# A change to a kernel

A Trainium2 kernel in raw Bass. Each change is traced through the code before it is run; then its result is given, and at the end why.

## The inputs

From the reference program:

~~~python
D_MODEL = 1024
BATCH = 1
SEQ = 1024
DEPTH = 2
DEC_BATCH = 8
DEC_SEQ = 4
PAST_LEN = 8192
PAGE_SIZE = 128
N_MIXERS = 2
BRANCH = D_MODEL
HEAD_DIM = 128
N_HEADS = BRANCH // HEAD_DIM
HEAD_DK = HEAD_DIM
HEAD_DV = HEAD_DIM
CONV_W = 3
HGRN_CHUNK = 64
N_CONV_LAYERS = (DEPTH + 1) // 2
N_HGRN_LAYERS = DEPTH // 2
RMS_EPS = 1e-6
LOG_F_FLOOR = -20.0
kernel_name = "hybrid_shortconv_hgrn2_decode_step"
_drawn_inputs = setup_inputs
def setup_inputs(seed: int = 0) -> dict:
    key = jax.random.key(seed)
    ks = jax.random.split(key, 11)
    E = BRANCH
    return {
        "x_prompt": jax.random.normal(ks[0], (BATCH, SEQ, D_MODEL), jnp.float32),
        "x_sample": jax.random.normal(ks[1], (DEC_BATCH, DEC_SEQ, D_MODEL), jnp.float32),
        "state_conv": jax.random.normal(ks[2], (N_CONV_LAYERS, DEC_BATCH, CONV_W - 1, E), jnp.float32),
        "state_hgrn": 0.5 * jax.random.normal(ks[3], (N_HGRN_LAYERS, DEC_BATCH, N_HEADS, HEAD_DK, HEAD_DV), jnp.float32),
        "norm_pre": 1.0 + 0.05 * jax.random.normal(ks[4], (DEPTH, D_MODEL), jnp.float32),
        "w_in": jax.random.normal(ks[5], (DEPTH, D_MODEL, 4 * E), jnp.float32) * D_MODEL ** -0.5,
        "conv_w": jax.random.normal(ks[6], (N_CONV_LAYERS, CONV_W, E), jnp.float32) * CONV_W ** -0.5,
        "hgrn_lb_logits": 0.5 * jax.random.normal(ks[7], (N_HGRN_LAYERS, E), jnp.float32),
        "hgrn_onorm": 1.0 + 0.05 * jax.random.normal(ks[8], (N_HGRN_LAYERS, HEAD_DV), jnp.float32),
        "w_out": jax.random.normal(ks[9], (DEPTH, E, D_MODEL), jnp.float32) * E ** -0.5,
        "norm_post": 1.0 + 0.05 * jax.random.normal(ks[10], (DEPTH, D_MODEL), jnp.float32),
    }
def setup_inputs(seed=0):
    import zlib
    import numpy as np
    out = dict(_drawn_inputs(seed))
    spreads = {}
    factors = {}
    for name, (base, spread) in spreads.items():
        noise = np.random.default_rng([zlib.crc32(name.encode()), seed]).standard_normal(out[name].shape)
        drawn = base * np.exp(spread * noise) if base else spread * noise
        out[name] = __import__('jax').numpy.asarray(drawn.astype(out[name].dtype))
    for name, factor in factors.items():
        out[name] = (out[name] * factor).astype(out[name].dtype)
    return out
~~~

## The kernel

This version passes the check below. Parts that the changes do not touch are left out, as marked.

~~~python
from contextlib import ExitStack
import concourse.bass as bass
from concourse import mybir
F32 = mybir.dt.float32
F32R = mybir.dt.float32r
U8 = mybir.dt.uint8
ALU = mybir.AluOpType
ACT = mybir.ActivationFunctionType
AX = mybir.AxisListType
P = 128
D = 1024
KT = D // P
NP = 1024
NB, NS = 8, 4
NSAMP = NB * NS
T = NP + NSAMP
CH = T // 3
NCH = 3
CK = NP // P
EPS = 1e-6
F_FLOOR = 2.061153622438558e-09
QSCALE = float(P) ** -0.5
B4 = 4
LEVELS = (4, 8, 16, 32, 64)
# ... lines 25 to 27 left out
HT, QT = T // 2, T // 4
# ... lines 29 to 33 left out
class Events:
    def __init__(self, sem, names):
        self.sem, self.names = sem, list(names)
        self.index = {n: k for k, n in enumerate(self.names)}
        self.cursor = 0
    def now(self, name):
        assert self.names[self.cursor % len(self.names)] == name, (name, self.names[self.cursor % len(self.names)])
        self.cursor += 1
        return self.sem
    def many(self, *names):
        for n in names:
            self.now(n)
        return self.sem, len(names)
    def at(self, round_, name):
        return round_ * len(self.names) + self.index[name] + 1
def build(nc, x_prompt, x_sample, state_conv, state_hgrn, norm_pre, w_in, conv_w, lb_logits, onorm,
          w_out, norm_post, y_prompt, y_sample, conv_p, conv_s, hgrn_p, hgrn_s):
    ctx = ExitStack()
    with ctx:
        def sb(name, shape, dt=F32):
            return ctx.enter_context(nc.sbuf_tensor(name, shape, dt))
        def sem(name):
            return ctx.enter_context(nc.semaphore(name))
# ... lines 57 to 63 left out
        arena = sb("arena", [P, ARENA])
# ... lines 65 to 158 left out
        r_am = pl.take(CK * P)
        r_kt = pl.take((CK + 1) * P)
        r_K = pl.take(T)
        r_Q, r_f, r_q, r_kr, r_vr, r_g = [pl.take(T) for _ in range(6)]
# ... lines 163 to 174 left out
        lbh = sb("lbh", [P, 2])
        r_o = r_kr
        r_sq = r_Q
# ... lines 178 to 182 left out
        o_t = rows_at(5 * D + 224 + T)
        o_g = rows_at(8 * T + 64)
        o_tr = [rows_at(8 * T + 64 + (1 + i) * D) for i in range(2)]
        assert 8 * T + 64 + 3 * D <= ARENA
        def o_part(i, half):
            rows = (wraw[:, 0].rearrange("p k c -> p (k c)"), wraw[:, 1].rearrange("p k c -> p (k c)"), r_q, r_vr)[i]
            return rows[:, half * HALF:(half + 1) * HALF]
        bank = [ctx.enter_context(nc.psum_tensor(f"bank{i}", [P, 512], F32)) for i in range(8)]
        x1_dram = nc.dram_tensor("x1_scratch", (T, D), F32, kind="Internal").ap()
        h1_dram = nc.dram_tensor("h1_scratch", (P, KT, T), F32, kind="Internal").ap()
        o_dram = nc.dram_tensor("o_scratch", (KT - 2, P, T), F32, kind="Internal").ap()
# ... lines 194 to 199 left out
        pool_ev = Events(sem("pool_ev"), ["id0", "id"] + [f"m{m}{s}" for m in MASKED for s in "abc"]
                         + [f"b{g}{s}" for g in range(3) for s in "abc"] + ["d0", "d1", "d2", "qb0"])
        S_AN = Events(sem("start_act_norm"), ["sq", "sd"])
        S_AT = Events(sem("start_act_split"), ["hi"])
        S_DN = Events(sem("start_dve_norm"), ["rs", "xn"])
        S_DT = Events(sem("start_dve_split"), ["ta", "tb"])
        S_LO = Events(sem("start_dve_lo"), ["lo"])
        T_DVE = Events(sem("sums_dve"), ["t1", "t3", "l5", "l7", "t2", "t4", "l6", "l4"])
        T_ACT = Events(sem("sums_act"), ["h5", "h7", "h6", "h4"])
        S_PE = Events(sem("start_pe"), ["ta", "tb"])
        eps_set = sem("eps_set")
        K_PE, K_DVE, K_ACT = sem("const_pe"), sem("const_dve"), sem("const_act")
        F_DVE = Events(sem("first_dve"), ["st", "cw", "a0", "a1", "a2", "last", "o"])
        W_HI = Events(sem("block_hi"), PRODUCTS)
        W_LO = Events(sem("block_lo"), ["s3", "s1", "m1", "m2", "s2", "s4", "m6", "m7", "m5", "m4", "m3"])
        M_PE = Events(sem("block_product"), [f"{m}{q}" for m in PRODUCTS for q in range(2)])
        C_ACT = Events(sem("conv_act"), [f"{s}{side}{q}" for side in "ab" for s in ("m1", "u2", "m7") for q in range(2)]
                       + ["g1", "g0"])
        PAIR = [f"c{x}{{}}{q}" for x in ("11", "22", "21") for q in range(2)]
        C_DVE = Events(sem("conv_dve"), [n.format("a") for n in PAIR] + ["u0", "u10", "u11", "st", "cw", "a0", "a1", "a2", "last"]
                       + [n.format("b") for n in PAIR[0:2]] + ["acc0"] + [n.format("b") for n in PAIR[2:]])
        O_DVE = Events(sem("conv_out_dve"), ["acc10", "acc11", "o"])
# ... lines 222 to 224 left out
        A_PO = Events(sem("out_act"), ["s0", "s1", "sd1", "sq", "sd2"])
        V_PO = Events(sem("out_dve"), ["t0", "ms", "t1", "rs", "x1", "rs2", "xn"])
        P_TR = Events(sem("turn_pe"), ["ta", "tb"])
        V_TR = Events(sem("turn_dve"), ["ga", "gb", "lo"])
        A_TR = Events(sem("turn_act"), ["hi"])
        A_P2 = Events(sem("out2_act"), ["s0", "s1", "sd1"])
        V_P2 = Events(sem("out2_dve"), ["t0", "ms", "t1", "rs", "x"])
        first_half_x = sem("first_half_x")
        V_Y = Events(sem("out2_sum"), ["y0", "y1"])
        PR = Events(sem("rec_pe"), ["vt", "dg", "L4", "kst", "L8", "os", "L16", "us", "L32", "L64",
# ... lines 235 to 241 stand in the diff
        H_ACT = Events(sem("pair_act"), [f"{w}{q}" for q in QUARTER for w in ("m1", "u2", "m7", "u4", "x")])
        H_DVE = Events(sem("pair_dve"), [f"{w}{q}" for q in QUARTER for w in ("c11", "c22", "c21")])
        H_HI = Events(sem("pair_hi"), PRODUCTS)
# ... lines 245 to 251 stand in the diff
        lb_set = sem("lb_set")
# ... lines 253 to 259 stand in the diff
        g_in = sem("norm_post_in")
        xr_in = [sem(f"residual_in{i}") for i in range(3)]
        stored = [sem(f"rows_stored{i}") for i in range(3)]
        cout = sem("conv_out")
        NW1 = 4
# ... lines 265 to 273 left out
        def wsrc(w, col):
            return w[:, bass.ds(col, P)].rearrange("(k p) c -> p k c", p=P)
        def emptied(n):
            return n + 1
        def bank_use(n):
# ... lines 279 to 285 stand in the diff
        def raw_in(p, slot):
            return 16 * p + (368, 352)[slot]
        SPLIT_OUT = {4: (1, 2), 5: (3,), 6: (4,), 7: (5,), 8: (6, 7)}
        def rows_of(i):
            return P if i < CK else NSAMP
# ... lines 291 to 293 left out
        def _(sp):
# ... lines 295 to 318 left out
            def load_pair(n, side, first=False):
                p = 2 * n + side
                for slot, t in ((0, 1 + 2 * side), (1, 2 * side)):
# ... lines 322 to 324 left out
                    else:
                        sp.wait_ge(W_LO.sem, W_LO.at(p - 1, ("m4", "m3")[slot]))
# ... lines 327 to 342 left out
            for k in range(KT):
                if k < 2:
                    sp.wait_ge(W_LO.sem, W_LO.at(LASTP, ("m4", "m3")[k]))
# ... lines 346 to 386 left out
            def load_tiles(n, side):
                p = 2 * n + side
                for slot, col in ((0, (ZC, FC + P)[side]), (1, (QC + P, VC + P)[side])):
                    src = wsrc(w_in[1], n * P + col)
                    sp.wait_ge(H_LO.sem, H_LO.at(p - 1, ("m4", "m3")[slot]))
# ... lines 392 to 396 left out
            def load_head(h):
                sp.dma_start(o_back[:, (2 * h + 1) * T:(2 * h + 2) * T], o_dram[h]).then_inc(o_in[h], 16)
            for k in range(KT):
                if k == 0:
                    sp.wait_ge(H_LO.sem, H_LO.at(LASTH, "m4"))
                    load_w(NW3, wrows(w_out[1], O_SEQ[0]), 0, None, False)
                    sp.wait_ge(H_LO.sem, H_LO.at(LASTH, "m3"))
# ... lines 404 to 490 left out
        def _(pe):
# ... lines 492 to 526 left out
            def first_group(g):
# ... lines 528 to 533 left out
                cols = slice(q % 2 * QT, (q % 2 + 1) * QT)
# ... lines 535 to 559 left out
            def pair_products(j, side, first=False):
# ... lines 561 to 589 left out
                block_product(p, "m6", X, False, lambda q: pe.wait_ge(C_ACT.sem, C_ACT.at(j - 1, f"m1{s}{q}")))
                block_product(p, "m7", Z_BANKS, True, z_free)
                block_product(p, "m5", X, False, lambda q: pe.wait_ge(C_ACT.sem, C_ACT.at(j - 1, f"u2{s}{q}")))
                if first and side == 0:
                    pe.wait_ge(T_DVE.sem, T_DVE.at(0, "l4"))
                block_product(p, "m4", Z_BANKS, False, lambda q: pe.wait_ge(C_ACT.sem, C_ACT.at(j - 1, f"m7{s}{q}")))
                block_product(p, "m3", X, False, lambda q: pe.wait_ge(C_DVE.sem, C_DVE.at(j - 1, f"c22{s}{q}")))
# ... lines 597 to 601 left out
            pe.wait_ge(C_DVE.sem, C_DVE.at(KT - 2, "last"))
# ... lines 603 to 666 left out
            def level(h, m):
# ... lines 668 to 678 left out
                mm.then_inc(PR.now(f"L{m}"), 1)
# ... lines 680 to 685 left out
            def rec(h, s, last):
# ... lines 687 to 695 left out
                    nc.tensor.transpose(bank[7][0:STK, 128:256], r_vt[:, CK * P:CK * P + STK], ident[:, :]).then_inc(PR.now("vt"), 1)
# ... lines 697 to 708 left out
                elif s == 5:
                    pe.wait_ge(VR.sem, VR.at(h, "w4"))
                    level(h, 8)
                    pe.wait_ge(AR.sem, AR.at(h, "kts"))
# ... lines 713 to 719 left out
                    mm.then_inc(PR.now("os"), 1)
                elif s == 6:
                    pe.wait_ge(VR.sem, VR.at(h, "w8"))
                    level(h, 16)
                    pe.wait_ge(AR.sem, AR.at(h, "vt"))
# ... lines 725 to 727 left out
                    mm.then_inc(PR.now("us"), 1)
                elif s == MID:
                    pe.wait_ge(VR.sem, VR.at(h, "w16"))
                    level(h, 32)
                elif s == 7:
                    pe.wait_ge(VR.sem, VR.at(h, "w32"))
                    level(h, 64)
                elif s == 8:
                    pe.wait_ge(VR.sem, VR.at(h, "w64"))
                    for c in range(CK):
                        mm = nc.tensor.transpose(bank[5 + c // 4][:, tokens(c % 4)], r_K[:, tokens(c)], ident[:, :])
                    mm.then_inc(PR.now("kt"), 1)
                elif s == 9:
                    pe.wait_ge(AR.sem, AR.at(h, "kt"))
# ... lines 742 to 744 left out
                    mm.then_inc(PR.now("u"), 1)
                elif s == 10:
                    pe.wait_ge(VR.sem, VR.at(h, f"s{CK - 1}"))
                    for c in range(CK):
                        dst = bank[3 + c // 4][:, tokens(c % 4)]
# ... lines 750 to 752 left out
                        if c % 4 == 3:
                            mm.then_inc(PR.now(f"o{c // 4}"), 1)
            def pair_quarter(j, g, last, first=False):
# ... lines 756 to 799 left out
                pe.wait_ge(H_ACT.sem, H_ACT.at(p, f"m7{q}"))
# ... lines 801 to 836 left out
            def last_z(name, q):
                cols = slice(q * QT, (q + 1) * QT)
# ... lines 839 to 855 left out
            pe.wait_ge(Z_ACT.sem, Z_ACT.at(0, "a0"))
# ... lines 857 to 862 left out
            pe.wait_ge(Z_ACT.sem, Z_ACT.at(0, "a1"))
# ... lines 864 to 895 left out
        def _(act):
            A = nc.scalar.activation
            def split_hi(s, half, used, dst=None):
                act.wait_ge(w_in_s[s], (half + LOADED) * 16)
                act.wait_ge(proj_done, used)
                A(wsplit[:, s, 0] if dst is None else dst, wraw[:, s], ACT.Copy).then_inc(w_hi, 1)
            def normalise(i):
# ... lines 903 to 909 left out
                A(small[0:r, 16 + i:17 + i], small[0:r, i:i + 1], ACT.Sqrt, bias=eps[0:r, :],
                  scale=1.0 / D).then_inc(S_AN.now("sd"), 1)
            def first_hi(t):
# ... lines 913 to 915 left out
                A(wsplit[:, t % 2, 0], wraw[:, t % 2], ACT.Copy).then_inc(w_hi, 1)
# ... lines 917 to 952 left out
            def sums_hi(name, event, dst):
# ... lines 954 to 957 left out
                A(B_OP[dst][0], h_raw[:, kk * KH:(kk + 1) * KH, tt * HT:(tt + 1) * HT],
                  ACT.Copy).then_inc(T_ACT.now(name), 1)
            def block_hi(p, name, first=False):
# ... lines 961 to 964 left out
                elif name in ("m6", "m7", "m5", "m3"):
                    act.wait_ge(W_LO.sem, W_LO.at(p, {"m6": "s2", "m7": "s3", "m5": "s1", "m3": "s4"}[name]))
# ... lines 967 to 972 left out
                A(w_block(name)[0], A_RAW[name], ACT.Copy).then_inc(W_HI.now(name), 1)
# ... lines 974 to 987 left out
            def move(j, what, s, banks, product, dst, guard):
                p = 2 * j - 2 + "ab".index(s)
                for q in range(2):
# ... lines 991 to 993 left out
                    A(dst[:, q * QT:(q + 1) * QT], bank[banks[q]][:, 0:QT], ACT.Copy).then_inc(C_ACT.now(f"{what}{s}{q}"), 1)
            def conv_pair(j, side, first=False, last=False):
# ... lines 996 to 1029 left out
                if side:
                    act.wait_ge(C_DVE.sem, C_DVE.at(j - 1, "c22b1"))
                    A(o_raw[:, bass.ds(j * T + HT, HT)], c_gate[:, HT:], ACT.Silu).then_inc(C_ACT.now("g1"), 1)
                if following:
                    block_hi(p + 1, "m4")
                if side:
                    act.wait_ge(C_DVE.sem, C_DVE.at(j - 1, "c21b1"))
                    A(o_raw[:, bass.ds(j * T, HT)], c_gate[:, 0:HT], ACT.Silu).then_inc(C_ACT.now("g0"), 1)
            def conv_o_hi(k):
# ... lines 1039 to 1043 left out
                A(planes(reg_a)[0][:, k], o_raw[:, k * T:(k + 1) * T], ACT.Copy).then_inc(oc_hi, 1)
            def out_hi(k):
# ... lines 1046 to 1048 left out
                A(wout_tile(reg_b, k)[0].rearrange("p (k c) -> p k c", k=KT), wraw[:, n % 2], ACT.Copy).then_inc(w_hi, 1)
# ... lines 1050 to 1060 left out
            for half in range(2):
                act.wait_ge(tail_pe, 2)
                A(c_last18[0:18, half * 512:(half + 1) * 512], bank[6 + half][0:18, :], ACT.Copy).then_inc(tail_act, 1)
            def square(src, dst, ev, name, col, r):
                A(dst[0:r, :], src, ACT.Square, accum_out=small[0:r, col:col + 1]).then_inc(ev.now(name), 1)
            def col(n, what):
                return 8 * (n % 2) + ("a", "b", "ms", "sd", "rs", "ms2", "sd2", "rs2").index(what)
            def root(n, src, dst, r, scale=1.0 / D):
                return A(small[0:r, col(n, dst):col(n, dst) + 1], small[0:r, col(n, src):col(n, src) + 1], ACT.Sqrt,
                         bias=eps[0:r, :], scale=scale)
# ... lines 1071 to 1078 left out
            def turned_hi(i):
                r = rows_of(i)
                act.wait_ge(V_TR.sem, V_TR.at(i, "gb"))
                A(planes(reg_a)[0][:, :, i * P:i * P + r], o_tr[i % 2].rearrange("p (k t) -> p k t", k=KT)[:, :, 0:r],
                  ACT.Copy).then_inc(A_TR.now("hi"), 1)
            def evac(kind, c, done):
                act.wait_ge(proj_done, done)
                src = bank[c][:, 0:CH]
                cols = slice(c * CH, (c + 1) * CH)
                if kind == "q":
                    A(r_q[:, cols], src, ACT.Silu).then_inc(bank_free[c], 1)
                elif kind == "v":
                    A(r_vr[:, cols], src, ACT.Copy).then_inc(bank_free[c], 1)
                else:
                    A(r_f[:, cols], src, ACT.Sigmoid)
                    A(r_kr[:, cols], src, ACT.Sigmoid, scale=-1.0).then_inc(bank_free[c], 1)
# ... lines 1095 to 1098 left out
            for i in range(TT):
                r = rows_of(i)
                act.wait_ge(V_PO.sem, V_PO.at(i, "ms"))
                root(i, "ms", "sd", r).then_inc(A_PO.now("sd1"), 1)
# ... lines 1103 to 1116 left out
            turned_hi(TT - 1)
            def turn_hi(h):
                act.wait_ge(o_rdy, h + 1)
                A(reg_b[:, h * 2 * T:h * 2 * T + T], r_o, ACT.Copy).then_inc(o_hi, 1)
            def back_hi(n):
# ... lines 1122 to 1127 stand in the diff
                    if last is not None:
                        act.wait_ge(s0_out, h * 16)
                    act.dma_start(states, state_hgrn[0, :, bass.ds(h, 1)].rearrange("b h k v -> k (b h) v")).then_inc(s0_in, 16)
                    act.wait_ge(PR.sem, PR.at(h, "vt"))
                    A(v_stk[0:STK, :], bank[7][0:STK, P:2 * P], ACT.Copy).then_inc(AR.now("vh"), 1)
                    for half in range(2):
                        ins = A(r_vt[:, half * 512:(half + 1) * 512], bank[5 + half][:, :], ACT.Copy)
                    ins.then_inc(AR.now("vt"), 1)
                    if final:
                        turn_hi(last)
                    elif last is not None:
                        act.wait_ge(o_rdy, last + 1)
                        act.dma_start(o_dram[bass.ds(last, 1)].rearrange("h p t -> p (h t)"), r_o).then_inc(o_st, 16)
                elif s == 4:
                    act.wait_ge(PR.sem, PR.at(h, "kst"))
                    act.wait_ge(pool_rec, h + 1)
                    A(kv_stk[0:STK, CK * P:], bank[7][0:STK, 0:P], ACT.Copy).then_inc(AR.now("kts"), 1)
                elif s == 5:
                    act.wait_ge(PR.sem, PR.at(h, "os"))
                    A(r_os[0:NSAMP, :], bank[7][0:NSAMP, 0:P], ACT.Copy).then_inc(AR.now("os"), 1)
# ... lines 1148 to 1154 stand in the diff
                    act.wait_ge(PR.sem, PR.at(h, "kt"))
                    for half in range(2):
                        ins = A(r_kt[:, half * 512:(half + 1) * 512], bank[5 + half][:, :], ACT.Copy)
                    ins.then_inc(AR.now("kt"), 1)
                elif s == 10:
                    act.wait_ge(PR.sem, PR.at(h, "o1"))
                    for half in range(2):
                        A(r_sq[:, half * 512:(half + 1) * 512], bank[3 + half][:, :], ACT.Square).then_inc(AR.now(f"sq{half}"), 1)
                elif s == 11:
                    act.wait_ge(VR.sem, VR.at(h, "r1"))
                    A(small[:, 16:16 + CK], small[:, 0:CK], ACT.Sqrt, bias=eps[:, :], scale=1.0 / P).then_inc(AR.now("sd"), 1)
                    A(small[0:NSAMP, 16 + CK:17 + CK], small[0:NSAMP, CK:CK + 1], ACT.Sqrt, bias=eps[0:NSAMP, :],
                      scale=1.0 / P).then_inc(AR.now("sds"), 1)
                    act.wait_ge(VR.sem, VR.at(h, f"s{CK - 1}"))
                    act.dma_start(hgrn_p[0, 0, bass.ds(h, 1)].rearrange("h k v -> k (h v)"),
                                  r_sc[:, (CK - 1) * P:CK * P]).then_inc(sp_out, 16)
            def token_top(name, event, done=None):
                act.wait_ge(H_SUM.sem, H_SUM.at(0, event))
                src = {"m6": T_B22, "m7": T_B12, "m5": T_B11, "m4": T_B21}[name]
                if name == "m5":
                    act.wait_ge(H_SUM.sem, H_SUM.at(0, "l7"))
                if name == "m4":
                    act.wait_ge(H_SUM.sem, H_SUM.at(0, "l5"))
                A(H_OP[name][0], src, ACT.Copy).then_inc(H_TOP.now(f"h{name[1]}"), 1)
            def pair_hi(p, name, first=False):
                if name in ("m1", "m2"):
                    act.wait_ge(w_in_s[1], raw_in(p, 1))
                elif name == "m4":
                    act.wait_ge(w_in_s[0], raw_in(p, 0))
                else:
                    act.wait_ge(H_LO.sem, H_LO.at(p, {"m6": "s2", "m7": "s3", "m5": "s1", "m3": "s4"}[name]))
                if not first:
                    act.wait_ge(H_PE.sem, H_PE.at(p - 1, f"{name}1"))
                else:
                    act.wait_ge(proj_done, G_IN2 + (6 if name in ("m1", "m2") else 9))
                A(h_block(name)[0], H_RAW[name], ACT.Copy).then_inc(H_HI.now(name), 1)
            def both(ap, q):
                return ap.rearrange("p (h q t) -> p h q t", h=2, q=2)[:, :, q, :]
            def forget(h, q):
                act.wait_ge(H_DVE.sem, H_DVE.at(2 * h - 1, f"c21{q}"))
# ... lines 1195 to 1207 stand in the diff
                if n == 6:
                    for k in range(3):
                        act.wait_ge(stored[k], 48)
                    act.wait_ge(V_TR.sem, V_TR.at(TT - 1, "lo"))
                    act.wait_ge(h_st[0], 80)
# ... lines 1213 to 1215 left out
                if n == 4:
                    split_hi(0, (NW2 + 2) // 2 + 1, G_IN2 + 5)
                    token_top("m6", "t2")
                if n == 5:
                    for name in ("m1", "m2"):
                        pair_hi(0, name, True)
                    token_top("m7", "t3")
                if n == 6:
                    token_top("m5", "t1")
                if n == 7:
                    token_top("m4", "t4")
            for name in PRODUCTS[2:]:
                pair_hi(0, name, True)
# ... lines 1229 to 1236 stand in the diff
                X, Y, Z = H_BANKS[g]
                top, low = ((r_q, r_g), (r_vr, r_kr))[side]
                first_half, second_half = slice(q * QT, (q + 1) * QT), slice(HT + q * QT, HT + (q + 1) * QT)
                before = (p, 0) if q else (p - 1, 1)
# ... lines 1241 to 1246 stand in the diff
                    if last is not None or g:
                        act.wait_ge(H_DVE.sem, H_DVE.at(before[0], f"c21{before[1]}"))
                    A(mv_u2, bank[X][:, 0:QT], ACT.Copy).then_inc(H_ACT.now(f"u2{q}"), 1)
                elif name == "m7":
                    A(mv_m7, bank[Z][:, 0:QT], ACT.Copy).then_inc(H_ACT.now(f"m7{q}"), 1)
                elif name == "m5":
                    if g == 0 and last is not None:
                        act.wait_ge(o_rdy, last + 1)
                    if g == 2:
                        act.wait_ge(VR.sem, VR.at(j - 1, "k"))
                        if last is not None:
                            act.wait_ge(o_st, 16 * (j - 1))
                    A(low[:, second_half], bank[X][:, 0:QT], ACT.Copy).then_inc(H_ACT.now(f"u4{q}"), 1)
                else:
                    A(top[:, second_half], bank[X][:, 0:QT], ACT.Copy).then_inc(H_ACT.now(f"x{q}"), 1)
            def silus(j):
                act.wait_ge(H_DVE.sem, H_DVE.at(2 * j - 2, "c211"))
                act.wait_ge(H_ACT.sem, H_ACT.at(2 * j - 2, "x1"))
                A(r_q, r_q, ACT.Silu).then_inc(FN.now("s"), 1)
                A(r_g, r_g, ACT.Silu).then_inc(FN.now("g"), 1)
            def iteration(j, last, final=False):
                for g in range(4):
                    for name in PRODUCTS:
# ... lines 1270 to 1276 stand in the diff
                            silus(j)
                        if (g, name) == (3, "m6"):
                            if final:
                                act.wait_ge(w_in_s[1], raw_in(LASTH + 1, 1))
# ... lines 1281 to 1291 stand in the diff
                iteration(j, j - 2)
            iteration(KT - 1, KT - 3, True)
            def move_parts(first, last):
                for n in range(first, last):
                    act.wait_ge(part_done, n + 1)
                    A(o_part(n // 2, n % 2), bank[n % 3][:, :], ACT.Copy).then_inc(part_moved, 1)
            def split_out(k):
                act.wait_ge(w_in_s[k % 2], raw_in(LASTH + 1 + k % 2 + k // 2, k % 2))
                act.wait_ge(Z_PE.sem, Z_PE.at(0, "x1"))
                A(wout_tile(reg_a, k)[0].rearrange("p (k c) -> p k c", k=KT), wraw[:, k % 2], ACT.Copy).then_inc(w_hi, 1)
            def z_sum(q):
                act.wait_ge(Z_PE.sem, Z_PE.at(0, f"a{q}"))
                A(h_mv[:, q * QT:(q + 1) * QT], bank[(0, 2)[q]][:, 0:QT], ACT.Copy).then_inc(Z_ACT.now(f"a{q}"), 1)
            def z_gate(q):
                act.wait_ge(Z_PE.sem, Z_PE.at(0, f"x{q}"))
                act.wait_ge(o_rdy, KT - 1)
# ... lines 1308 to 1314 stand in the diff
            z_gate(1)
            act.wait_ge(Z_DVE.sem, Z_DVE.at(0, "b1"))
# ... lines 1317 to 1322 stand in the diff
                for k in SPLIT_OUT.get(s, ()):
                    split_out(k)
                if s == 9:
                    act.wait_ge(w_lo, NW3 + KT)
# ... lines 1327 to 1346 left out
            for n in range(TT):
# ... lines 1348 to 1350 left out
                root(n, "ms", "sd", r).then_inc(A_P2.now("sd1"), 1)
        @block.vector
        def _(dve):
            V = nc.vector
            def split_lo(count, s, dst=None, hi=None):
                dve.wait_ge(w_hi, count)
                d, h = (wsplit[:, s, 1], wsplit[:, s, 0]) if dst is None else (dst, hi)
# ... lines 1358 to 1365 left out
            def normalise(i):
                r = P if i < 8 else NSAMP
                dve.wait_ge(S_AN.sem, S_AN.at(i, "sd"))
# ... lines 1369 to 1374 left out
            def token_lo(q):
                dve.wait_ge(S_AT.sem, S_AT.at(q, "hi"))
                cols = slice(q % 2 * QT, (q % 2 + 1) * QT)
                for kk in range(2):
                    op = B_OP[(("m1", "m4"), ("m2", "m3"))[kk][q // 2]]
                    ins = V.tensor_tensor(op[1][:, :, cols], h_raw[:, kk * KH:(kk + 1) * KH, q * QT:(q + 1) * QT],
# ... lines 1381 to 1428 left out
            def taps(j, ev, round_):
# ... lines 1430 to 1436 left out
                V.tensor_scalar(accs, us[:, :, 0:NS], c_w[:, 0:1], None, ALU.mult).then_inc(ev.now("a0"), 1)
# ... lines 1438 to 1448 left out
            def sums_lo(name, hi_name, src, dst):
                dve.wait_ge(T_ACT.sem, T_ACT.at(0, hi_name))
                V.tensor_tensor(B_OP[dst][1], src, B_OP[dst][0].bitcast(F32), ALU.subtract).then_inc(T_DVE.now(name), 1)
            def block_sums(p, *names):
                for name in names:
# ... lines 1454 to 1460 left out
                    elif name == "s2":
                        dve.wait_ge(W_LO.sem, W_LO.at(p, "m2"))
# ... lines 1463 to 1485 left out
            for q in range(NQ):
                dve.wait_ge(proj_done, 2 * NQ + q + 1)
                cols = slice(q * QT, (q + 1) * QT)
                V.tensor_tensor(c_acc[:, cols], bank[J0_BANK[q]][:, 0:QT], c_acc[:, cols], ALU.mult).then_inc(bank_free[q], 1)
# ... lines 1490 to 1501 left out
            V.tensor_tensor(o_raw[:, 0:T], o_raw[:, 0:T], c_acc, ALU.mult).then_inc(F_DVE.now("o"), 1)
            def combine(j, what, s, moved, product, banks, dst, src):
                p = 2 * j - 2 + "ab".index(s)
                for q in range(2):
                    dve.wait_ge(C_ACT.sem, C_ACT.at(j - 1, f"{moved}{s}{q}"))
                    dve.wait_ge(M_PE.sem, M_PE.at(p, f"{product}{q}"))
                    cols = slice(q * QT, (q + 1) * QT)
                    V.tensor_tensor(dst[:, cols], src[:, cols], bank[banks[q]][:, 0:QT],
                                    ALU.add).then_inc(C_DVE.now(f"{what}{s}{q}"), 1)
            def conv_o_lo(k):
                dve.wait_ge(oc_hi, k + 1)
                hi, lo = planes(reg_a)
                V.tensor_tensor(lo[:, k], o_raw[:, k * T:(k + 1) * T], hi[:, k].bitcast(F32), ALU.subtract).then_inc(oc_lo, 1)
# ... lines 1515 to 1517 left out
            def last_half(j):
                for q in range(2):
                    dve.wait_ge(M_PE.sem, M_PE.at(2 * j - 1, f"m3{q}"))
                    cols = slice(HT + q * QT, HT + (q + 1) * QT)
# ... lines 1522 to 1528 left out
            def conv_pair(j, side, first=False, last=False):
# ... lines 1530 to 1540 left out
                else:
                    for q in range(2):
                        dve.wait_ge(M_PE.sem, M_PE.at(p - 1, f"m3{q}"))
# ... lines 1544 to 1592 left out
            def scaled_y(n, r, V_ev, A_ev, sources, x_ready, split=False):
# ... lines 1594 to 1601 left out
                V.reciprocal(col(n, "rs", r), col(n, "sd", r)).then_inc(V_ev.now("rs"), 1)
# ... lines 1603 to 1607 left out
                part = slice(HALF if split else 0, D)
                return V.scalar_tensor_tensor(o_x[n % 3][0:r, part], o_t[0:r, part], col(n, "rs", r), o_x[n % 3][0:r, part],
                                              ALU.mult, ALU.add)
            def turned(i):
                r = rows_of(i)
                dst = o_tr[i % 2].rearrange("p (k t) -> p k t", k=KT)
# ... lines 1614 to 1617 left out
                for half, (name, g_name) in enumerate((("ta", "ga"), ("tb", "gb"))):
# ... lines 1619 to 1622 left out
                    V.tensor_tensor(dst[:, 4 * half:4 * half + 4, 0:r], src, g, ALU.mult).then_inc(V_TR.now(g_name), 1)
# ... lines 1624 to 1656 left out
            def level(h, m):
                dve.wait_ge(VR.sem, VR.at(h, f"u{m // 2}"))
                dve.wait_ge(PR.sem, PR.at(h, f"L{m}"))
                nb = NP // (2 * m)
                kl, _ = pairs(r_K[:, 0:NP], m)
                _, qr = pairs(r_Q[:, 0:NP], m)
                tt = r_tt[:, 0:NP // 2].rearrange("p (b two r) -> p b two r", two=2, r=m // 2)[:, :, :, 0]
                tl, tr = tt[:, :, 0], tt[:, :, 1]
# ... lines 1665 to 1682 stand in the diff
                return ap.rearrange("p (b n) -> p b n", n=n)[:, :, i]
            def prepare(h):
                if h is not 0:
                    dve.wait_ge(H_ACT.sem, H_ACT.at(2 * h - 1, "x1"))
                V.tensor_copy(r_vt[:, CK * P:CK * P + STK].rearrange("p (g t) -> p g t", g=3),
                              r_vr[:, NP:].unsqueeze(1).broadcast_to([P, 3, NSAMP])).then_inc(VR.now("v3"), 1)
                dve.wait_ge(FN.sem, FN.at(h, "a1"))
# ... lines 1690 to 1695 stand in the diff
            def lower_bound(h):
                V.tensor_copy(lbh[:, :].unsqueeze(2), lb[:, :, bass.ds(h, 1)]).then_inc(lb_set, 1)
            def gate(h):
                dve.wait_ge(ot_done, h + 1)
                if h is not KT - 1:
                    dve.wait_ge(FN.sem, FN.at(h + 1, "g"))
# ... lines 1702 to 1704 left out
                for a, b, src in ((0, 512, bank[5][:, :]), (512, NP, bank[6][:, :]), (NP, T, bank[7][:, 256:256 + NSAMP])):
                    ins = V.scalar_tensor_tensor(r_o[:, a:b], src, cst[:, ONRM:ONRM + 1], r_g[:, a:b], ALU.mult, ALU.mult)
                ins.then_inc(o_rdy, 1)
            def turn_lo(n):
                h = O_SEQ[n]
                dve.wait_ge(o_hi, n + 1)
                low = o_back[:, (2 * h + 1) * T:(2 * h + 2) * T]
                V.tensor_tensor(reg_b[:, (2 * h + 1) * T:(2 * h + 2) * T], r_o if h >= KT - 2 else low,
                                reg_b[:, 2 * h * T:2 * h * T + T].bitcast(F32), ALU.subtract).then_inc(o_lo, 1)
            def rec(h, s, last):
                one, two, three = [r_am[:, i * (T // B4):(i + 1) * (T // B4)] for i in range(3)]
                f1, f2, f3 = [every(r_f, B4, i) for i in (1, 2, 3)]
                t1 = every(r_tt[:, :], 2, 1)
                if s == 0:
                    if last is not None:
                        gate(last)
                    dve.wait_ge(VR.sem, VR.at(h, "tt"))
                    V.tensor_tensor(one, f1, t1, ALU.mult).then_inc(VR.now("g3"), 1)
# ... lines 1723 to 1726 left out
                    V.tensor_tensor(three, one, f1, ALU.mult).then_inc(VR.now("it"), 1)
                    dve.wait_ge(VR.sem, VR.at(h, "it"))
                    V.tensor_tensor(one, three, f3, ALU.mult).then_inc(VR.now("i2"), 1)
                elif s == 0.5:
                    dve.wait_ge(FN.sem, FN.at(h, "Q"))
                    dve.wait_ge(VR.sem, VR.at(h, "i2"))
                    for ap, i, factor, name in ((r_Q, 0, two, "q0"), (r_Q, 2, f2, "q2"), (r_Q, 3, t1, "q3"),
                                                (r_K, 0, f1, "k0"), (r_K, 2, one, "k2"), (r_K, 3, three, "k3")):
                        V.tensor_tensor(every(ap, B4, i), every(ap, B4, i), factor, ALU.mult).then_inc(VR.now(name), 1)
                elif s == 1:
                    dve.wait_ge(PR.sem, PR.at(h, "vt"))
                    dve.wait_ge(AR.sem, AR.at(h, "vh"))
                    third = slice(2 * NSAMP, 3 * NSAMP)
# ... lines 1740 to 1742 left out
                elif s == 3:
                    dve.wait_ge(PR.sem, PR.at(h, "dg"))
                    dve.wait_ge(VR.sem, VR.at(h, "k3"))
                    for half in range(2):
                        ins = V.tensor_tensor(r_am[:, half * 512:(half + 1) * 512].rearrange("p (c t) -> p c t", c=4),
# ... lines 1748 to 1760 left out
                    V.tensor_copy(r_qb[:, :].rearrange("p (b s) -> p b s", b=NB)[:, :, 0:NS],
                                  r_Q[:, NP:].rearrange("p (b s) -> p b s", b=NB)).then_inc(VR.now("qb"), 1)
# ... lines 1763 to 1765 left out
                elif 4 <= s <= 6:
                    level(h, 1 << (s - 2))
                    if s == 4:
                        dve.wait_ge(AR.sem, AR.at(h, "kts"))
# ... lines 1770 to 1776 left out
                elif s == 6.25:
                    dve.wait_ge(PR.sem, PR.at(h, "us"))
# ... lines 1779 to 1781 left out
                    V.tensor_tensor(st, st, tot.unsqueeze(2).broadcast_to([P, NB, P]), ALU.mult).then_inc(VR.now("ss"), 1)
                    dve.wait_ge(VR.sem, VR.at(h, "ss"))
# ... lines 1784 to 1786 left out
                elif s == 9:
                    dve.wait_ge(PR.sem, PR.at(h, "u"))
                    for c in range(CK):
                        cols = slice(c * P, (c + 1) * P)
# ... lines 1791 to 1798 left out
                elif s == 10:
                    for half in range(2):
                        dve.wait_ge(AR.sem, AR.at(h, f"sq{half}"))
                        V.tensor_reduce(small[:, 4 * half:4 * half + 4], r_sq[:, half * 512:(half + 1) * 512]
                                        .rearrange("p (c v) -> p c v", c=4), AX.X, ALU.add).then_inc(VR.now(f"r{half}"), 1)
                elif s == 11:
                    dve.wait_ge(AR.sem, AR.at(h, "sd"))
                    V.reciprocal(small[:, 32:32 + CK], small[:, 16:16 + CK]).then_inc(VR.now("rs"), 1)
                    dve.wait_ge(AR.sem, AR.at(h, "sds"))
# ... lines 1808 to 1825 left out
                    dve.wait_ge(H_LO.sem, H_LO.at(p, "m1"))
# ... lines 1827 to 1829 left out
                    ins = V.tensor_tensor(H_RAW["m7"], A22, A11, ALU.subtract)
# ... lines 1831 to 1856 left out
            token_low("m4", "h4")
# ... lines 1858 to 1866 left out
            def add_c11(j, g):
                side, q = g // 2, g % 2
                p = 2 * j - 2 + side
                top = (r_q, r_vr)[side][:, q * QT:(q + 1) * QT]
                dve.wait_ge(H_ACT.sem, H_ACT.at(p, f"m1{q}"))
                dve.wait_ge(H_PE.sem, H_PE.at(p, f"m2{q}"))
                V.tensor_tensor(top, top, bank[H_BANKS[g][1]][:, 0:QT], ALU.add).then_inc(H_DVE.now(f"c11{q}"), 1)
            def add_c22(j, g):
                side, q = g // 2, g % 2
                p = 2 * j - 2 + side
                low = (r_g, r_kr)[side][:, HT + q * QT:HT + (q + 1) * QT]
                dve.wait_ge(H_ACT.sem, H_ACT.at(p, f"u4{q}"))
                V.tensor_tensor(low, low, mv_m7, ALU.add).then_inc(H_DVE.now(f"c22{q}"), 1)
            def add_c21(j, g):
                side, q = g // 2, g % 2
                p = 2 * j - 2 + side
                low = (r_g, r_kr)[side][:, q * QT:(q + 1) * QT]
                dve.wait_ge(H_PE.sem, H_PE.at(p, f"m4{q}"))
                V.tensor_tensor(low, mv_u2, bank[H_BANKS[g][2]][:, 0:QT], ALU.add).then_inc(H_DVE.now(f"c21{q}"), 1)
            def next_pair(p, name):
# ... lines 1887 to 1890 left out
                elif name == "m2":
                    pair_lo(p, "m2")
# ... lines 1893 to 1896 left out
            def iteration(j, last, final=False):
                h = j - 1
                if last is None:
# ... lines 1900 to 1902 left out
                for g in range(4):
                    for name in PRODUCTS:
                        if name == "m2":
                            add_c11(j, g)
                        elif name == "m5":
                            add_c22(j, g)
                        elif name == "m4":
                            add_c21(j, g)
                        if (g, name) == (0, "m2"):
                            rec(h, 0, last)
                        elif (g, name) == (0, "m4"):
# ... lines 1914 to 1944 stand in the diff
            iteration(KT - 1, KT - 3, True)
            def z_low(q):
                part = slice(q * QT, (q + 1) * QT)
                dve.wait_ge(Z_ACT.sem, Z_ACT.at(0, f"a{q}"))
# ... lines 1949 to 1954 left out
            for s in (0, 0.5, 1):
                rec(KT - 1, s, KT - 2)
# ... lines 1957 to 1960 left out
            for s in range(2, 12):
                if s == 7:
                    rec(KT - 1, 6.25, KT - 2)
                    rec(KT - 1, MID, KT - 2)
                rec(KT - 1, s, KT - 2)
# ... lines 1966 to 2003 left out
~~~

## The check

Each version is built for the chip and then run in the instruction-level simulator with its race detector on. The run must end, and the outputs must be finite and agree with the reference within bounds. A version can fail by a data race, a semaphore race, a deadlock, NaN or inf, wrong values, a read of memory that it has not written, or a refusal by the build. The simulator fills memory that was never written with NaN and refuses most reads of bytes that still belong to an earlier tile.

## Change 1, to the kernel above

~~~diff
--- before.py
+++ after.py
@@ -235,7 +235,7 @@
                                     "kt", "u", "o0", "o1"])
         VR = Events(sem("rec_dve"), ["v3", "f", "tt", "k", "g3", "rr", "i1", "it", "i2", "q0", "q2", "q3", "k0", "k2", "k3",
                                      "vl", "vs", "am", "as", "w2", "u2", "qb", "k3c", "w4", "c4", "u4", "kl", "w8", "c8", "u8",
-                                     "w16", "c16", "u16", "ss", "sn0", "snew", "w32", "c32", "u32", "w64", "c64", "u64"]
+                                     "w16", "c16", "u16", "ss", "sn0", "snew", "w32", "u32", "w64", "u64"]
                     + [f"s{c}" for c in range(CK)] + ["r0", "r1", "rs", "rss", "on0", "on1", "ons"])
         QUARTER = range(2)
         H_PE = Events(sem("pair_product"), [f"{m}{q}" for q in QUARTER for m in PRODUCTS])
@@ -245,7 +245,8 @@
         H_LO = Events(sem("pair_lo"), ["s1", "m1", "s2", "m2", "s3", "s4", "m6", "m7", "m5", "m4", "m3"])
         H_SUM = Events(sem("tokens_dve"), ["t1", "t3", "t2", "l6", "t4", "l7", "l5", "l4"])
         H_TOP = Events(sem("tokens_act"), ["h6", "h7", "h5", "h4"])
-        FN = Events(sem("head_act"), ["s", "g", "f0", "k0", "a0", "Q", "f1", "k1", "a1"])
+        FN = Events(sem("head_act"), ["s", "g", "f0", "a0", "k0", "Q0", "f1", "a1", "k1", "Q"])
+        AR = Events(sem("rec_act"), ["vh", "vt", "kts", "os", "sqs", "c32", "c64", "kt", "sq0", "sq1", "sd", "sds"])
         Z_PE = Events(sem("last_z_pe"), ["a0", "b0", "x0", "a1", "b1", "x1"])
         Z_ACT = Events(sem("last_z_act"), ["a0", "x0", "a1", "x1", "lo"])
         Z_DVE = Events(sem("last_z_dve"), ["b0", "b1"])
@@ -253,7 +254,6 @@
         h_st = [sem(f"rows_turned_stored{i}") for i in range(2)]
         t_in = [sem(f"token_block_in{i}") for i in range(3)]
         o_st, o_in = sem("head_out"), [sem(f"head_back{h}") for h in range(KT - 2)]
-        AR = Events(sem("rec_act"), ["vh", "vt", "kts", "os", "sqs", "kt", "sq0", "sq1", "sd", "sds"])
         pool_rec = sem("rec_pool")
         ot_done, o_rdy, o_hi, o_lo = sem("ot_done"), sem("o_rdy"), sem("o_hi"), sem("o_lo")
         s0_in, s0_out, sp_out = sem("s0_in"), sem("s0_out"), sem("sp_out")
@@ -279,7 +279,7 @@
             return n - KT
         MID = 6.5
         H_BANKS = ((0, 1, 2), (1, 2, 0), (2, 0, 1), (0, 1, 2))
-        REC_AT = {(0, "m2"): 0, (0, "m5"): 1, (1, "m2"): 3, (2, "m1"): 4, (2, "m6"): 5, (2, "m7"): 6, (2, "m4"): MID,
+        REC_AT = {(0, "m2"): 0, (0, "m5"): 1, (1, "m2"): 3, (1, "m3"): 4, (2, "m2"): 5, (2, "m6"): 6, (2, "m5"): MID,
                   (2, "m3"): 7, (3, "m1"): 8, (3, "m2"): 9, (3, "m7"): 10}
         O_SEQ = (6, 0, 1, 2, 3, 4, 5, 7)
         O_SPLIT = {4: (1,), 5: (2,), 6: (3, 4), 7: (5,), 8: (6,)}
@@ -1122,6 +1122,14 @@
                 h = O_SEQ[n]
                 act.wait_ge(o_in[h], 16)
                 A(reg_b[:, h * 2 * T:h * 2 * T + T], o_back[:, (2 * h + 1) * T:(2 * h + 2) * T], ACT.Copy).then_inc(o_hi, 1)
+            def spread(h, m):
+                act.wait_ge(PR.sem, PR.at(h, f"L{m}"))
+                b = bank[3 + LEVELS.index(m) % 2]
+                for i in range(64 // m):
+                    rows, cols = slice(2 * i * m, (2 * i + 1) * m), slice((2 * i + 1) * m, (2 * i + 2) * m)
+                    ins = A(r_am[rows, :].rearrange("p (c t) -> p c t", c=CK)[:, :, cols],
+                            b[0:m, :].rearrange("p (c t) -> p c t", c=CK)[:, :, i * m:(i + 1) * m], ACT.Copy)
+                ins.then_inc(AR.now(f"c{m}"), 1)
             states = r_s.rearrange("p (b v) -> p b v", b=NB)
             def rec(h, s, last, final=False):
                 if s == 1:
@@ -1148,7 +1156,11 @@
                     act.wait_ge(AR.sem, AR.at(h, "os"))
                     A(bank[7][0:NSAMP, P:2 * P], r_os[0:NSAMP, :], ACT.Square,
                       accum_out=small[0:NSAMP, CK:CK + 1]).then_inc(AR.now("sqs"), 1)
+                elif s == MID:
+                    act.wait_ge(VR.sem, VR.at(h, "c16"))
+                    spread(h, 32)
                 elif s == 7:
+                    spread(h, 64)
                     act.wait_ge(VR.sem, VR.at(h, "snew"))
                     act.dma_start(hgrn_s[0, :, bass.ds(h, 1)].rearrange("b h k v -> k (b h) v"), states).then_inc(s0_out, 16)
                 elif s == 8:
@@ -1195,13 +1207,14 @@
                 if q == 0:
                     act.wait_ge(VR.sem, VR.at(h - 1, "k3"))
                 A(both(r_f, q), both(r_kr, q), ACT.Sigmoid).then_inc(FN.now(f"f{q}"), 1)
-                A(both(r_kr, q), both(r_kr, q), ACT.Sigmoid, scale=-1.0).then_inc(FN.now(f"k{q}"), 1)
+            def keep(h, q):
                 act.wait_ge(FN.sem, FN.at(h, f"f{q}"))
                 act.wait_ge(lb_set, h + 1)
                 A(both(r_f, q), both(r_f, q), ACT.Identity, bias=lbh[:, 0:1], scale=lbh[:, 1:2]).then_inc(FN.now(f"a{q}"), 1)
-            def scale_q(h, events):
+                A(both(r_kr, q), both(r_kr, q), ACT.Sigmoid, scale=-1.0).then_inc(FN.now(f"k{q}"), 1)
+            def scale_q(h, a, e, events):
                 act.wait_ge(FN.sem, FN.at(h, "s"))
-                A(r_Q, r_q, ACT.Copy, scale=QSCALE).then_inc(*FN.many(*events))
+                A(r_Q[:, a:e], r_q[:, a:e], ACT.Copy, scale=QSCALE).then_inc(*FN.many(*events))
             def preload(fn):
                 A(small[:, 47:48], eps[:, :], fn)
             for n, (i, c) in enumerate(FIRST):
@@ -1229,8 +1242,8 @@
             for c in range(NCH):
                 act.wait_ge(bank_free[c], emptied(bank_use(NW2) + NCH))
             act.wait_ge(lb_set, 1)
-            A(r_f, r_f, ACT.Identity, bias=lbh[:, 0:1], scale=lbh[:, 1:2]).then_inc(*FN.many("s", "g", "f0", "k0", "a0"))
-            scale_q(0, ("Q", "f1", "k1", "a1"))
+            A(r_f, r_f, ACT.Identity, bias=lbh[:, 0:1], scale=lbh[:, 1:2]).then_inc(*FN.many("s", "g", "f0", "a0", "k0"))
+            scale_q(0, 0, T, ("Q0", "f1", "a1", "k1", "Q"))
             def move(j, g, name, last):
                 side, q = g // 2, g % 2
                 p = 2 * j - 2 + side
@@ -1241,6 +1254,8 @@
                 act.wait_ge(H_PE.sem, H_PE.at(p, f"{name}{q}"))
                 if name == "m1":
                     if g == 0:
+                        act.wait_ge(FN.sem, FN.at(j - 1, "Q0"))
+                    elif g == 1:
                         act.wait_ge(FN.sem, FN.at(j - 1, "Q"))
                     A(top[:, first_half], bank[X][:, 0:QT], ACT.Copy).then_inc(H_ACT.now(f"m1{q}"), 1)
                 elif name == "m6":
@@ -1270,7 +1285,11 @@
                         if name not in ("m2", "m4"):
                             move(j, g, name, last)
                         if (g, name) == (0, "m1") and last is not None:
-                            forget(j - 1, 1)
+                            keep(j - 1, 1)
+                        if (g, name) == (0, "m6") and last is not None:
+                            scale_q(j - 1, QT, T, ("Q",))
+                        if g % 2 and not (final and g == 3) and name != "m3":
+                            pair_hi(2 * j - 2 + (g + 1) // 2, name)
                         if (g, name) in REC_AT:
                             rec(j - 1, REC_AT[g, name], last)
                         if (g, name) == (2, "m5"):
@@ -1281,11 +1300,13 @@
                                 act.wait_ge(H_PE.sem, H_PE.at(LASTH, "m21"))
                                 A(wsplit[:, 1, 0], wraw[:, 1], ACT.Copy).then_inc(w_hi, 1)
                             forget(j, 0)
+                            keep(j, 0)
                             preload(ACT.Sqrt)
-                        if (g, name) == (3, "m5"):
+                        if (g, name) == (3, "m3"):
                             rec(j - 1, 11, last)
-                            scale_q(j, ("Q",))
-                        if g % 2 and not (final and g == 3):
+                            scale_q(j, 0, QT, ("Q0",))
+                            forget(j, 1)
+                        if g % 2 and not (final and g == 3) and name == "m3":
                             pair_hi(2 * j - 2 + (g + 1) // 2, name)
             iteration(1, None)
             with act.Fori(2, KT - 1) as j:
@@ -1308,7 +1329,8 @@
                 A(r_g[:, HT + q * QT:HT + (q + 1) * QT], bank[(0, 2)[q]][:, 0:QT], ACT.Silu).then_inc(Z_ACT.now(f"x{q}"), 1)
             act.wait_ge(H_DVE.sem, H_DVE.at(LASTH, "c211"))
             z_sum(0)
-            forget(KT - 1, 1)
+            keep(KT - 1, 1)
+            scale_q(KT - 1, QT, T, ("Q",))
             z_gate(0)
             z_sum(1)
             rec(KT - 1, 1, KT - 2, True)
@@ -1317,6 +1339,8 @@
             A(r_g[:, 0:HT], r_g[:, 0:HT], ACT.Silu).then_inc(Z_ACT.now("lo"), 1)
             split_out(0)
             for s in range(2, 12):
+                if s == 7:
+                    rec(KT - 1, MID, KT - 2)
                 rec(KT - 1, s, KT - 2)
                 for n in O_SPLIT.get(s, ()):
                     back_hi(n)
@@ -1665,18 +1689,13 @@
                 V.tensor_tensor(qr, qr, tl.unsqueeze(2).broadcast_to([P, nb, m]), ALU.mult)
                 V.tensor_tensor(kl, kl, tr.unsqueeze(2).broadcast_to([P, nb, m]), ALU.mult).then_inc(VR.now(f"w{m}"), 1)
                 b = bank[3 + LEVELS.index(m) % 2]
-                if m >= 32:
-                    for i in range(64 // m):
-                        rows, cols = slice(2 * i * m, (2 * i + 1) * m), slice((2 * i + 1) * m, (2 * i + 2) * m)
-                        dst = r_am[rows, :].rearrange("p (c t) -> p c t", c=CK)[:, :, cols]
-                        ins = V.tensor_copy(dst, b[0:m, :].rearrange("p (c t) -> p c t", c=CK)[:, :, i * m:(i + 1) * m])
-                else:
+                if m < 32:
                     dst = r_am.rearrange("p (c b two r) -> p c b two r", c=CK, two=2, r=m)[:, :, :, 1, :]
                     shape = [P, CK, 64 // m, m]
                     mask = masks[m][:, :].rearrange("p (b r) -> p b r", r=m)
                     ins = V.copy_predicated(dst, mask.unsqueeze(1).broadcast_to(shape),
                                             b[:, :].rearrange("p (c b r) -> p c b r", c=CK, r=m))
-                ins.then_inc(VR.now(f"c{m}"), 1)
+                    ins.then_inc(VR.now(f"c{m}"), 1)
                 dve.wait_ge(VR.sem, VR.at(h, f"w{m}"))
                 V.tensor_tensor(tl, tl, tr, ALU.mult).then_inc(VR.now(f"u{m}"), 1)
             def every(ap, n, i):
@@ -1690,6 +1709,7 @@
                 V.tensor_scalar(r_f, r_f, F_FLOOR, None, ALU.max).then_inc(VR.now("f"), 1)
                 dve.wait_ge(VR.sem, VR.at(h, "f"))
                 V.tensor_tensor(r_tt[:, :], every(r_f, 2, 0), every(r_f, 2, 1), ALU.mult).then_inc(VR.now("tt"), 1)
+                dve.wait_ge(FN.sem, FN.at(h, "k1"))
                 if h is not 0:
                     dve.wait_ge(sp_out, h * 16)
                 V.tensor_scalar(r_K, r_kr, lbh[:, 1:2], None, ALU.mult).then_inc(VR.now("k"), 1)
@@ -1914,31 +1934,31 @@
                             rec(h, 0.5, last)
                         elif (g, name) == (0, "m3"):
                             rec(h, 1, last)
-                        elif (g, name) == (1, "m6"):
+                        elif (g, name) == (1, "m2"):
                             rec(h, 3, last)
-                        elif (g, name) == (2, "m1"):
+                        elif (g, name) == (1, "m3"):
                             rec(h, 4, last)
                         elif (g, name) == (2, "m2"):
                             lower_bound(j)
+                            rec(h, 5, last)
                         elif (g, name) == (2, "m6"):
-                            rec(h, 5, last)
+                            rec(h, 6, last)
                         elif (g, name) == (2, "m7"):
-                            rec(h, 6, last)
                             rec(h, 6.25, last)
-                        elif (g, name) == (2, "m4"):
+                        elif (g, name) == (2, "m5"):
                             rec(h, MID, last)
                         elif (g, name) == (2, "m3"):
                             rec(h, 7, last)
-                        elif (g, name) == (3, "m6"):
+                        elif (g, name) == (3, "m2"):
                             rec(h, 9, last)
-                        elif (g, name) == (3, "m5"):
-                            rec(h, 10, last)
                         elif (g, name) == (3, "m4"):
                             rec(h, 11, last)
                         if final and (g, name) == (3, "m7"):
                             split_lo(NWZ + 1, 1)
                         if g % 2 and not (final and g == 3):
                             next_pair(2 * j - 2 + (g + 1) // 2, name)
+                        if (g, name) == (3, "m7"):
+                            rec(h, 10, last)
             iteration(1, None)
             with dve.Fori(2, KT - 1) as j:
                 iteration(j, j - 2)
~~~

### Trace

1. Hunks in order.
- VR drops `c32`, `c64`.
- FN becomes s, g, f0, a0, k0, Q0, f1, a1, k1, Q. AR gains `c32`, `c64` after `sqs` and is declared earlier.
- REC_AT moves steps 4, 5, 6 and MID.
- ACT gains `spread(h, m)`: banks 4 and 3 into `r_am`, called at MID and at 7.
- `forget` is split into `forget` (f) and `keep` (a, k). `scale_q` takes a column range.
- `move` waits on Q0 at g 0 and on Q at g 1.
- ACT `iteration`: `keep(j - 1, 1)` at (0, m1), rest of Q at (0, m6), `pair_hi` before rec except for m3, step 11 with Q0 and f1 at (3, m3).
- Tail: `keep`, `scale_q`, and MID at s 7.
- DVE `level` loses the copies for m 32 and 64. `prepare` waits on k1. DVE steps are re-placed.

2. Event order, since `now` asserts it.
- FN: head 0 spends 5 + 5 in two `many` calls. Iteration 1 emits s, g at (2, m5), f0, a0, k0 at (3, m6), Q0, f1 at (3, m3): 7, cursor 17.
- A loop trip emits a1, k1, Q, then those seven: exactly 10. Iteration 7 does the same, and the tail emits a1, k1, Q. Total 80.
- AR per head: vh, vt (step 1), kts (4), os, sqs (5), c32 (MID), c64 (7), kt, sq0, sq1, sd, sds. This matches.
- VR: step 6.25 at (2, m7) gives ss, sn0, snew; MID at (2, m5) gives w32, u32; step 7 gives w64, u64. This matches.

3. `spread` shapes. m 32: i 0 takes rows 0:32, cols 32:64; i 1 takes rows 64:96, cols 96:128; the source is `b[0:32]`, with 64 columns per chunk cut at 0:32 and 32:64. m 64: rows 0:64, cols 64:128 from `b[0:64]`. Starts are 0 or 64, the data is 4-byte, and ScalarE may read PSUM. The three regions are disjoint. LEVELS index 3 gives bank 4, index 4 gives bank 3.

4. Can PE overwrite bank 3 or 4 under ACT? L64 goes to bank 3, last read by c16 on DVE; PE waits `VR.at(h, "w32")`, which is past c16. L32 goes to bank 4, last read by c8; PE waits w16, past c8. The next writer is step 10, `bank[3 + c // 4]`. Its printed wait is `VR.at(h, "s7")`, which no longer covers the copies directly. However, PE step 9 earlier waits `AR.at(h, "kt")`, and AR counts c32 and c64 before kt. The same wait orders PE's reading of `r_am` after the spread. During c32 PE may write bank 3 while ACT reads bank 4: different banks.

5. Does anything else write `r_am` beside the spread? c16 is the last DVE write, and ACT waits `VR.at(h, "c16")` at MID. The next DVE writes are `one`, `two`, `three` of the next head, after `gate` of this head or at least after PE's o1 chain through sq and r1. Ordered.

6. Does DVE's scaling of `r_K`, `r_Q` still wait for PE? `level` keeps `dve.wait_ge(PR.sem, PR.at(h, f"L{m}"))` ahead of it. Kept.

7. `keep` delays the `r_kr` write. The reader is `V.tensor_scalar(r_K, r_kr, lbh...)`; a1 no longer implies k1, and the new line `dve.wait_ge(FN.sem, FN.at(h, "k1"))` stands directly before it. `r_o` is `r_kr`, but `gate(last)` writes it in `rec(h, 0)`, after `prepare` on DVE and behind its own wait on `k`, `VR.at(last + 1, "k")`. `keep` itself waits `f{q}` before reading `r_f` and before overwriting `r_kr`.

8. `lbh` lifetime: `lower_bound(j)` at (2, m2) of trip j overwrites head j-1's bounds. `keep(j - 1, 1)` read them at (0, m1); DVE has waited for k1, past a1. `keep(j, 0)` waits `lb_set` at j + 1. Closed both ways.

9. `forget(j, 1)` now runs before the trip ends. T is 1056, QT 264, so quarter 1 includes the sample columns 1024:1056, which `forget(j, 0)` never touched; its k3 wait might be too early for later sample uses of `r_f`. ACT's step 11 directly before it waits `VR.at(h, "r1")`, which lies past every VR event through s7. Its input `r_kr` needs c211: `forget` waits `H_DVE.at(2*j - 1, "c211")`, emitted by `add_c21` at (3, m4) before DVE enters step 11.

10. `r_Q` is also `r_sq`. Q0 at (3, m3) writes 0:264 after the r1 wait, so both reduces have ended. The rest follows in the next trip. DVE's step 0.5 waits Q, the last event, hence all columns.

11. `r_q`: trip j writes 0:264 at (0, m1) after Q0, and 264:528 at (1, m1) after Q. The x move at (0, m3) writes 528:792 with no printed Q wait, while `scale_q(j - 1, QT, T)` read those columns at (0, m6). Race? Both are ACT instructions; three ACT moves or DMA-bearing steps lie between them, the u4 move among them. The x move waits for PE's m3, which itself waits for the u4 move, and that move's increment also covers the earlier read of `r_q`. No failure follows.

12. Deadlock in quarter 3, trip j. ACT (3, m1): `pair_hi`, then step 8. (3, m2): `pair_hi` m2; DVE runs step 9, then `next_pair`. (3, m6): `pair_hi`, f0, a0, k0. (3, m7): `pair_hi` m7, then step 10 emits sq0, sq1; DVE does `next_pair` m7 first, which has its H_HI, then step 10. DVE (3, m4): c211, then step 11 waits sd. ACT reaches sd at (3, m3) after `pair_hi` m5 (needs s1) and m4 (needs `raw_in` and PE's m41). The load behind `raw_in(2j, 0)` waits m4 of pair 2j-1, emitted in quarter 1. PE's m3 product depends on quarter 3 moves, not on DVE's pending `next_pair` m4. No cycle in the printed lines.

13. Quarters 1 and 2. (1, m3): ACT does step 4, then `pair_hi` m3; DVE does step 4 (needs kts), then `next_pair` m3. Consistent. (2, m5): ACT moves u4 first, then MID waits c16 and L32; DVE's `add_c22` needs that u4, already emitted, and w16 came at (2, m6). PE's placement inside `pair_quarter` is left out, but it uses the same REC_AT.

14. Trip 1 and tail. Trip 1 skips `keep` because head 0 was done whole. In the tail ACT does `z_sum(0)`, keep, Q before `z_gate(0)`, so DVE's `prepare` and step 0.5 can go on. At s 7 ACT runs MID then 7, as DVE does. Correction to step 11: between (0, m6) and (0, m3) the ACT moves are m7 and m5, plus step 1; the conclusion stands.

15. Weighing: no certain fault appears. The riskiest new access is ACT's reading of banks 3 and 4 against PE's step 10, closed by PE's `AR.at(h, "kt")` wait at step 9. The residual risk is in left-out lines that might name VR `c32` or `c64`, or read `r_kr` after a1. The forecast is a pass.

Verdict before the run: it passes the check (chance of passing: 83 in 100).

### Result

The version passed the check. It also gave the right result on a Trainium2 chip.

## Why change 1 passed

A near version failed with a data race:

~~~text
RaceCondition: Single-core race (core 0)
READ(arena) without proper synchronization with prior op WRITE(arena) which is Activation instruction #404, but this READ is only synchronized with Activation instructions through #403.
Prior Instruction I-5362 : ACT Activation out=[dt.float32@arena_set+6664:[[11800, 128], [528, 2], [1, 264]]] in=[dt.float32@arena_set+6664:[[11800, 128], [528, 2], [1, 264]], 0, -1, 0] func=ActivationFunctionType.Sigmoid  update:S[head_act]++1
[cut]
~~~

From that version to this one:

~~~diff
--- before.py
+++ after.py
@@ -1710,4 +1710,5 @@
                 dve.wait_ge(VR.sem, VR.at(h, "f"))
                 V.tensor_tensor(r_tt[:, :], every(r_f, 2, 0), every(r_f, 2, 1), ALU.mult).then_inc(VR.now("tt"), 1)
+                dve.wait_ge(FN.sem, FN.at(h, "k1"))
                 if h is not 0:
                     dve.wait_ge(sp_out, h * 16)
~~~

The weakest place is `prepare`. `keep` now does the affine step on `r_f` first (event `a1`) and only then rewrites `r_kr` in place with `scale=-1.0` (event `k1`); FN lists `"f1", "a1", "k1", "Q"`. The wait on `FN.at(h, "a1")` ahead of the clamp therefore no longer covers the second write. `V.tensor_scalar(r_K, r_kr, lbh[:, 1:2], ...)` reads all of `r_kr`, and `dve.wait_ge(FN.sem, FN.at(h, "k1"))` before it supplies the missing order.

The near version lacks that one line. Its message names an Activation Sigmoid, output equal to input, pattern `[528, 2], [1, 264]`, updating `head_act`. That fits the in-place half of `keep`; `forget` writes `r_f` from `r_kr`. The read is synchronized through #403, and the write is #404: one instruction short, as `a1` is to `k1`. The reader is cut from the message, but the added wait comes just ahead of the `V.tensor_scalar` that reads `r_kr` into `r_K`, and the race is gone with it. The rule comes from the message: a read must be synchronized with the write before it.

The moved copies also hold. PE waits `AR.at(h, "kt")` in step 9 before step 10 writes `bank[3 + c // 4]`, and AR counts `c32` and `c64` before `kt`.

The trace in hindsight. Step 7 decided it: it saw that `a1` no longer implies `k1` and quoted the added wait, the very line whose absence fails in the near version. The final weighing ranked the bank 3 and 4 reads as riskiest instead. Two slips of wording leave the conclusions standing. Step 7 says that the `k1` wait stands "directly before" the read of `r_kr`; for every head but 0 the `sp_out` wait stands between. Step 9 says "ACT's step 11 directly before it"; `scale_q(j, 0, QT, ("Q0",))` stands between, and the r1 wait still precedes `forget(j, 1)`. The recounts hold: 80 FN events, and two ACT moves plus step 1 between the Q write and the x move. Step 13 leaned on the left-out `pair_quarter`, and step 15 left open unseen uses of VR `c32` or `c64`; the built and passed run settles both.

To carry over. When two signalled writes on one engine are swapped so that the one a reader waited for now comes first, check every reader of the other buffer for a wait on the later event.
